# A change to a kernel

A Trainium2 kernel in Tile. Each change is traced through the code before it is run; then its result is given, and at the end why.

## The inputs

From the reference program:

~~~python
D_MODEL = 2048
BATCH = 1
SEQ = 256
DEPTH = 1
DEC_BATCH = 8
DEC_SEQ = 4
PAST_LEN = 2048
PAGE_SIZE = 128
MIX_WIDTH = D_MODEL
GLA_WIDTH = MIX_WIDTH // 2
HGRN_WIDTH = MIX_WIDTH - GLA_WIDTH
GLA_HEADS = 4
GLA_DK = GLA_WIDTH // 2 // GLA_HEADS
GLA_DV = GLA_WIDTH // GLA_HEADS
GLA_RANK = 16
GLA_TAU = 16.0
HGRN_EXPAND = 128
HGRN_HEADS = HGRN_WIDTH // HGRN_EXPAND
HGRN_DI = HGRN_WIDTH // HGRN_HEADS
D_FF = ((8 * D_MODEL // 3 + 255) // 256) * 256
CHUNK = 64
EPS = 1e-6
IN_SIZES = (GLA_HEADS * GLA_DK,
            GLA_HEADS * GLA_DK,
            GLA_WIDTH,
            GLA_RANK,
            GLA_WIDTH,
            HGRN_HEADS * HGRN_EXPAND,
            HGRN_HEADS * HGRN_EXPAND,
            HGRN_WIDTH,
            HGRN_WIDTH)
IN_WIDTH = sum(IN_SIZES)
kernel_name = "hymba_gla_hgrn2_macaron_step"
_drawn_inputs = setup_inputs
def setup_inputs(seed: int = 0) -> dict:
    key = jax.random.key(seed)
    ks = jax.random.split(key, 16)
    f32 = jnp.float32
    def nrm(k, shape, scale):
        return jax.random.normal(k, shape, f32) * scale
    return {
        "x_prompt": nrm(ks[0], (BATCH, SEQ, D_MODEL), 1.0),
        "x_sample": nrm(ks[1], (DEC_BATCH, DEC_SEQ, D_MODEL), 1.0),
        "state_gla": nrm(ks[2], (DEPTH, DEC_BATCH, GLA_HEADS, GLA_DK, GLA_DV), 1.0),
        "state_hgrn": nrm(ks[3], (DEPTH, DEC_BATCH, HGRN_HEADS, HGRN_EXPAND, HGRN_DI), 1.0),
        "norm_gains": 1.0 + nrm(ks[4], (DEPTH, 6, D_MODEL), 0.02),
        "ffn1_w_in": nrm(ks[5], (DEPTH, D_MODEL, 2 * D_FF), D_MODEL ** -0.5),
        "ffn1_w_out": nrm(ks[6], (DEPTH, D_FF, D_MODEL), D_FF ** -0.5),
        "ffn2_w_in": nrm(ks[7], (DEPTH, D_MODEL, 2 * D_FF), D_MODEL ** -0.5),
        "ffn2_w_out": nrm(ks[8], (DEPTH, D_FF, D_MODEL), D_FF ** -0.5),
        "mix_w_in": nrm(ks[9], (DEPTH, D_MODEL, IN_WIDTH), D_MODEL ** -0.5),
        "gla_w_gate_up": nrm(ks[10], (DEPTH, GLA_RANK, GLA_HEADS * GLA_DK), GLA_RANK ** -0.5),
        "gla_b_gate": nrm(ks[11], (DEPTH, GLA_HEADS * GLA_DK), 0.01),
        "gla_norm": 1.0 + nrm(ks[12], (DEPTH, GLA_DV), 0.02),
        "hgrn_gamma": nrm(ks[13], (DEPTH, HGRN_HEADS * HGRN_EXPAND), 0.1),
        "hgrn_norm": 1.0 + nrm(ks[14], (DEPTH, HGRN_DI), 0.02),
        "mix_w_out": nrm(ks[15], (DEPTH, MIX_WIDTH, D_MODEL), MIX_WIDTH ** -0.5),
    }
def setup_inputs(seed=0):
    import zlib
    import numpy as np
    out = dict(_drawn_inputs(seed))
    spreads = {}
    factors = {'gla_b_gate': 8.0, 'gla_norm': 5.893, 'hgrn_norm': 5.808}
    for name, (base, spread) in spreads.items():
        noise = np.random.default_rng([zlib.crc32(name.encode()), seed]).standard_normal(out[name].shape)
        drawn = base * np.exp(spread * noise) if base else spread * noise
        out[name] = __import__('jax').numpy.asarray(drawn.astype(out[name].dtype))
    for name, factor in factors.items():
        out[name] = (out[name] * factor).astype(out[name].dtype)
    return out
~~~

## The kernel

This version passes the check below. Parts that the changes do not touch are left out, as marked.

~~~python
import math
from contextlib import ExitStack
import concourse.bass as bass
import concourse.tile as tile
from concourse import mybir
from concourse.masks import make_identity
from concourse._compat import with_exitstack
F32 = mybir.dt.float32
F32R = mybir.dt.float32r
U8 = mybir.dt.uint8
AF = mybir.ActivationFunctionType
ALU = mybir.AluOpType
PSUM = bass.MemoryType.PSUM
P = 128
TP = 256
TS = 32
T = TP + TS
NB = 8
ST = 4
D = 2048
KT = D // P
DFF = 5632
CH = 512
NCH = DFF // CH
EPS = 1e-6
LEVELS = 8
QSCALE = 128.0 ** -0.5
RAW_BUFS = 3
HL_BUFS = 4
SCAN_LAG = 4
X_EARLY = 12
class Weights:
    def __init__(self, tc, rawp, hlp):
        self.tc, self.nc, self.rawp, self.hlp = tc, tc.nc, rawp, hlp
        self.srcs, self.raws, self.parts = [], {}, {}
        self.loaded = self.split = self.used = 0
        self.extra, self.extra_units = None, ()
        self.behind = None
    def begin_extra(self, pool, units):
        self.extra, self.extra_units = pool, units
    def add(self, src):
        self.srcs.append(src)
    def load(self):
        i, src = self.loaded, self.srcs[self.loaded]
        raw = self.rawp.tile([P, 1024], F32, name=f"raw{i}", tag="raw")
        if isinstance(src, list):
            for c, part in src:
                w = part.shape[2]
                self.nc.sync.dma_start(raw.rearrange("p (a b) -> p a b", b=512)[:, :, c:c + w], part)
        else:
            self.nc.sync.dma_start(raw.rearrange("p (a b) -> p a b", b=src.shape[2]), src)
        self.raws[i] = raw
        self.loaded += 1
    def fill(self):
        while self.loaded < min(len(self.srcs), self.split + RAW_BUFS):
            self.load()
    def part(self):
        for _ in self.pieces(1):
            pass
    def pieces(self, n):
        i = self.split
        raw = self.raws.pop(i)
        pool = self.extra if i in self.extra_units else self.hlp
        h = pool.tile([P, 1024], F32R, name=f"wh{i}", tag="wh")
        l = pool.tile([P, 1024], F32R, name=f"wl{i}", tag="wl")
        self.parts[i] = (h, l)
        self.split += 1
        for c in range(0, 1024, 1024 // n):
            c = slice(c, c + 1024 // n)
            i1 = self.nc.scalar.activation(h[:, c], raw[:, c], AF.Copy).ins
            i2 = self.nc.vector.tensor_tensor(l[:, c], raw[:, c], h[:, c].bitcast(F32), op=ALU.subtract).ins
            yield i1, i2
    def room(self):
        more = self.split in self.extra_units
        held = sum((i in self.extra_units) == more for i in range(self.used, self.split))
        return held < (2 if more else HL_BUFS)
    def ahead(self, most=99):
        if self.behind is not None:
            ins, self.behind = self.behind, None
            with self.tc.issue_after(ins):
                self.ahead(most)
            return
        self.fill()
        while self.split < len(self.srcs) and self.room() and most:
            self.part()
            self.fill()
            most -= 1
    def next(self):
        if self.used >= self.split:
            self.ahead()
        p = self.parts.pop(self.used)
        self.used += 1
        return p
@with_exitstack
def trunk_kernel(ctx, tc, x_prompt, x_sample, state_gla, state_hgrn, norm_gains, f1_in, f1_out, f2_in, f2_out,
# ... lines 96 to 98 left out
    V, S, G, PE = nc.vector, nc.scalar, nc.gpsimd, nc.tensor
    const = ctx.enter_context(tc.tile_pool(name="const", bufs=1))
    xpool = ctx.enter_context(tc.tile_pool(name="xpool", bufs=1))
    rawp = ctx.enter_context(tc.tile_pool(name="rawp", bufs=RAW_BUFS))
    hlp = ctx.enter_context(tc.tile_pool(name="hlp", bufs=HL_BUFS))
    mmp = ctx.enter_context(tc.tile_pool(name="mmp", bufs=5, space=PSUM))
    aux = ctx.enter_context(tc.tile_pool(name="aux", bufs=3, space=PSUM))
    sqp = ctx.enter_context(tc.tile_pool(name="sqp", bufs=2))
    colp = ctx.enter_context(tc.tile_pool(name="colp", bufs=2))
    tables = {AF.Exp: "natural_log_exp_and_others", AF.Ln: "natural_log_exp_and_others",
              AF.Sqrt: "sqrt_and_others", AF.Silu: "silu_and_others"}
    cur = {"set": None, "load": None, "users": []}
    def order(ins, before):
        tc.add_manual_dep(ins, before.name, mybir.DependencyInfo(mybir.DependencyClass.NoSync,
                                                                 mybir.DependencyReason.DATA), reason="act table")
    def act_set(func):
        if cur["set"] != tables[func]:
            ins = S.preload_act_table_set(tables[func]).ins
            for u in cur["users"]:
                order(ins, u)
            cur.update(set=tables[func], load=ins, users=[])
    def act(out, in_, func, **kw):
        act_set(func)
        ins = S.activation(out, in_, func, **kw).ins
        order(ins, cur["load"])
        cur["users"].append(ins)
        return ins
    def mmtile(name):
        return mmp.tile([P, 512], F32, name=name, tag="mm")
    def auxtile(name):
        return aux.tile([P, 512], F32, name=name, tag="aux")
    W = Weights(tc, rawp, hlp)
    def block_units(w, col, k0, nk, width=512):
        per = 1024 // width
        for k in range(k0, k0 + nk, per):
            W.add(w[k * P:(k + per) * P, col:col + width].rearrange("(k p) c -> p k c", p=P))
    def pair_units(w, col0, col1, nk):
        for k in range(0, nk, 2):
            W.add([(256 * i, w[k * P:(k + 2) * P, c:c + 256].rearrange("(k p) c -> p k c", p=P))
                   for i, c in enumerate((col0, col1))])
    def ffn_ops():
        ops = [("in", 0, 1)]
        for c in range(1, NCH - 1):
            ops += [("in", c, 1), ("out", c - 1, 1)]
        return ops + [("in", NCH - 1, 1), ("out", NCH - 2, 2)]
    def ffn_units(w_in, w_out):
        for kind, c, n in ffn_ops():
            if kind == "in":
                block_units(w_in, c * CH, 0, KT)
                block_units(w_in, DFF + c * CH, 0, KT)
            else:
                for o in range(4):
                    block_units(w_out, o * 512, 4 * c, 4 * n)
    HORDER = [("hfq", 0), ("hi", 0), ("hfq", 1), ("hi", 1), ("hfq", 2), ("hfq", 3)]
    def wider(n):
        return {i for i in range(n - 44, n + 4) if i // 2 % 3 == (n + 2) // 2 % 3}
    ffn_units(f1_in[0], f1_out[0])
    mixer_start = len(W.srcs)
    mi = mix_in[0]
    for g in range(2):
# ... lines 159 to 167 left out
    for o in range(4):
        block_units(mix_out[0], o * 512, 0, KT)
    ffn2_start = len(W.srcs)
    ffn_units(f2_in[0], f2_out[0])
    ident = const.tile([P, P], F32, name="ident")
    make_identity(nc, ident)
    onesD = const.tile([P, P], F32, name="onesD")
    G.memset(onesD, 1.0 / D)
    epst = const.tile([P, 1], F32, name="epst")
    G.memset(epst, EPS)
    gate = const.tile([P, 3], F32, name="gate")
    prm = const.tile([P, 111], F32, name="prm")
    hg1 = const.tile([P, 2 * KT], F32, name="hg1")
    lb = const.tile([P, 8], F32, name="lb")
    omlb = const.tile([P, 8], F32, name="omlb")
    AHEAD = 4
    UPDATED = 8
    EARLY = 4
    x = [xpool.tile([P, T], F32, name=f"x{k}") for k in range(KT)]
    y = [xpool.tile([P, T], F32, name=f"y{k}") for k in range(KT)]
    xh = [xpool.tile([P, T], F32R, name=f"xh{k}") for k in range(KT)]
    xl = [xpool.tile([P, T], F32R, name=f"xl{k}") for k in range(KT)]
    rt = xpool.tile([P, T], F32, name="rt")
    rp = xpool.tile([P, T], F32, name="rp")
    acc = xpool.tile([P, T], F32, name="acc")
    def gain(i, k):
        return prm[:, i * KT + k:i * KT + k + 1]
    def split_to(parts, src, col):
        i1 = S.activation(parts[0], src, AF.Copy, scale=col).ins
        i2 = V.scalar_tensor_tensor(parts[1], src, col, parts[0].bitcast(F32), op0=ALU.mult, op1=ALU.subtract).ins
        return i1, i2
    def split_x(gi, k):
        return split_to((xh[k], xl[k]), x[k], gain(gi, k))
    first = ExitStack()
    ldp = first.enter_context(tc.tile_pool(name="ld", bufs=4, side="right"))
    stage = ldp.tile([96, P], F32, name="stage", bufs=1)
    stage2 = ldp.tile([P, P], F32, name="stage2", bufs=1)
    G.memset(stage2, 0.0)
    S.dma_start(stage, norm_gains.rearrange("o g (k p) -> (o g k) p", p=P))
    G.dma_start(stage2[0:4, :], gla_b.rearrange("o (k p) -> (o k) p", p=P))
    G.dma_start(stage2[4:12, :], hgrn_gamma.rearrange("o (k p) -> (o k) p", p=P))
    G.dma_start(stage2[12:14, :], gla_norm.rearrange("o (k p) -> (o k) p", p=P))
    G.dma_start(stage2[14:15, :], hgrn_norm)
    xins = []
    for s in range(4):
        xin = ldp.tile([P, 3, 512], F32, name=f"xin{s}", tag="xin")
        V.memset(xin[:, 2, :], 0.0)
        nc.sync.dma_start(xin[:, 0:2, :], x_prompt[0, :, s * 512:(s + 1) * 512].rearrange("(t p) c -> p t c", p=P))
        nc.sync.dma_start(xin[0:TS, 2, :], x_sample[:, :, s * 512:(s + 1) * 512].rearrange("b t c -> (b t) c"))
        xins.append(xin)
        if s < RAW_BUFS:
            W.load()
    tp = auxtile("tp_prm")
    PE.transpose(tp[:, 0:96], stage, ident[0:96, 0:96])
    V.tensor_copy(prm[:, 0:96], tp[:, 0:96])
    def x_tile(k):
        s, c = k // 4, slice(k % 4 * P, (k % 4 + 1) * P)
        tp = auxtile(f"tp_x{k}")
        for t in range(2):
            PE.transpose(tp[:, t * P:(t + 1) * P], xins[s][:, t, c], ident)
        PE.transpose(tp[:, TP:TP + P], xins[s][:, 2, c], ident)
        if k % 2:
            S.activation(x[k], tp[:, 0:T], AF.Copy)
        else:
            V.tensor_copy(x[k], tp[:, 0:T])
        return split_x(0, k)
    pin = ()
    for k in range(AHEAD):
        if k % 2 == 0:
            unit = W.pieces(2)
        for part in (lambda: x_tile(k), lambda: next(unit)):
            with ExitStack() as es:
                for i in pin:
                    es.enter_context(tc.issue_after(i))
                pin = part()
        if k % 2 == 1:
            W.fill()
    def prm2():
        tp = auxtile("tp_prm2")
        PE.transpose(tp[:, 0:P], stage2, ident)
        V.tensor_copy(prm[:, 96:111], tp[:, 0:15])
    V.tensor_scalar(hg1[:, 0:KT], prm[:, 16:32], 0.5, None, op0=ALU.mult)
    V.tensor_scalar(hg1[:, KT:], prm[:, 80:96], 0.5, None, op0=ALU.mult)
    def lower_bounds():
        gam = prm[:, 100:108]
        V.tensor_tensor(lb, gam, gam, op=ALU.max)
        V.tensor_tensor(lb, gam, lb, op=ALU.subtract)
        act(lb, lb, AF.Exp)
        V.reciprocal(omlb, lb)
        V.tensor_tensor(omlb, lb, omlb, op=ALU.mult)
        V.tensor_tensor(lb, omlb, omlb, op=ALU.subtract)
        V.tensor_scalar(omlb, lb, -1.0, 1.0, op0=ALU.mult, op1=ALU.add)
    def sq_add(src, k, pool=0, late=KT, n=KT):
        sq = acc if k == 0 else sqp.tile([P, T], F32, name="sq", tag="sq")
        if k < late:
            ins = S.activation(sq, src, AF.Square).ins
        else:
            ins = V.tensor_tensor(sq, src, src, op=ALU.mult).ins
        if 0 < k < n:
            (G if k < pool else V).tensor_tensor(acc, acc, sq, op=ALU.add)
        return sq, ins
    def mean_cols(ms, parts, c0, c1, start):
        for i, part in enumerate(parts):
            for t, toks in enumerate(part):
                ins = PE.matmul(ms[:, c0 + t:c0 + t + 1], toks, onesD[:, 0:1], start=start and i + t == 0,
                                stop=i == len(parts) - 1, skip_group_check=True).ins
        rc = colp.tile([P, c1 - c0], F32, name="rc", tag="rc")
        act(rc, ms[:, c0:c1], AF.Sqrt, bias=epst)
        V.reciprocal(rc, rc)
        return rc, ins
    def spread(rc, name):
        ps = auxtile(name)
        for t in range(3):
            eye = ident if t < 2 else ident[:, P - TS:P]
            PE.matmul(ps[:, t * P:min(t * P + P, T)], rc[:, t:t + 1].broadcast_to([P, P]), eye, start=t == 0,
                      stop=True, skip_group_check=True)
        return ps
    def rstd(dst, parts, name):
        ms = auxtile(name)
        for i, part in enumerate(parts):
            PE.matmul(ms[:, 0:T], onesD, part, start=i == 0, stop=i == len(parts) - 1)
        act(dst, ms[:, 0:T], AF.Sqrt, bias=epst)
        return V.reciprocal(dst, dst).ins
    class PreNorm:
        def __init__(self, name, update, ahead):
            self.name, self.update, self.ahead, self.late = name, update, ahead, []
        def tick0(self, k):
            if k + self.ahead < KT:
                self.split = self.update(k + self.ahead)
        def tick1(self, k):
            if k < 8:
                with tc.issue_after(self.split[0]), tc.issue_after(self.split[1]):
                    for j in (2 * k, 2 * k + 1):
                        sq_add(x[j], j)
            if k == 9:
                ins = rstd(rt, (acc,), self.name)
                behind = [G.memset(gate[:, 0:1], 0.0).ins, V.tensor_copy(gate[:, 1:2], epst).ins,
                          S.activation(gate[:, 2:3], epst, AF.Copy).ins]
                with ExitStack() as es:
                    for i in behind:
                        order(i, ins)
                        es.enter_context(tc.issue_after(i))
                    for f in self.late:
                        f()
    class Fill:
        def __init__(self, pool, name, gains, gnext):
            self.gnext, self.name = gnext, name
            self.gains = pool.tile([P, EARLY], F32, name=f"{name}g")
            V.tensor_tensor(self.gains, gains[:, 0:EARLY], prm[:, gnext * KT:gnext * KT + EARLY], op=ALU.mult)
            self.tiles = [[[pool.tile([P, T], F32R, name=f"{name}{n}{p}{k}") for p in "hl"] for k in range(EARLY)]
                          for n in "xy"]
        def old(self):
            for k in range(EARLY):
                split_to(self.tiles[0][k], x[k], gain(self.gnext, k))
        def new(self, k):
            if k < EARLY:
                split_to(self.tiles[1][k], y[k], self.gains[:, k:k + 1])
        def products(self, mm, ps):
            self.ps = auxtile(self.name)
            n = 0
            for dst, parts in ((ps, self.tiles[0]), (self.ps[:, 0:T], self.tiles[1])):
                for k in range(EARLY):
                    for ready in mm(dst, k, parts[k], dst is not ps and k == EARLY - 1):
                        with ExitStack() as es:
                            if n >= 2:
                                es.enter_context(tc.issue_after(self.mean))
                            ready()
                        n += 1
                        if n == 8:
                            self.go()
        def scaled(self):
            self.sum = sqp.tile([P, T], F32, name="fsum", tag="pn")
            S.activation(self.sum, self.ps[:, 0:T], AF.Copy)
            V.tensor_tensor(self.sum, self.sum, self.scale[:, 0:T], op=ALU.mult)
        def total(self, ps):
            V.tensor_tensor(self.sum, self.sum, ps, op=ALU.add)
            return self.sum
    def post_norm(gcol, gnext, lasts, name, fill):
        parts = [[sq[:, c:c + P] for c in (0, P, T - P)] for sq in (acc, *(sq for sq, _ in lasts))]
        rc, fill.mean = mean_cols(auxtile(name), parts, 0, 3, True)
        with tc.issue_after(lasts[-1][1]):
            W.ahead(1)
        def update(k):
            V.tensor_tensor(y[k], y[k], fill.scale[:, 0:T], op=ALU.mult)
            ins = V.scalar_tensor_tensor(x[k], y[k], gcol(k), x[k], op0=ALU.mult, op1=ALU.add).ins
            return *split_x(gnext, k), ins
        def go():
            fill.scale = spread(rc, name + "s")
            for k in range(UPDATED):
                with ExitStack() as es:
                    if k == 1:
                        es.enter_context(tc.issue_after(ins[2]))
                    ins = update(k)
                if k == AHEAD:
                    W.behind = ins[0]
        fill.go = go
        return update
    def block(name, nk, rhs, evac, width=512, tick=None, tail=1, hold=False, most=99, fill=None):
        nf, per = width // P, 1024 // width
        nu = nk // per
        ps = [mmtile(f"{name}_{f}") for f in range(nf)]
        ws = [W.next() for _ in range(EARLY // per)] if fill else []
        def mm3(dst, w, f, k, parts, start, stop):
            c = (k % per) * width + f * P
            yield lambda: PE.matmul(dst, w[0][:, c:c + P], parts[0], start=start, stop=False)
            yield lambda: PE.matmul(dst, w[0][:, c:c + P], parts[1], start=False, stop=False)
            yield lambda: PE.matmul(dst, w[1][:, c:c + P], parts[0], start=False, stop=stop)
        def mm(w, f, k):
            if not fill or f or k >= EARLY:
                for ready in mm3(ps[f][:, 0:T], w, f, k, rhs(k), k == 0, k == nk - 1):
                    ready()
        if fill:
            fill.products(lambda dst, k, parts, stop: mm3(dst, ws[k // per], 0, k, parts, k == 0, stop), ps[0][:, 0:T])
        for u in range(nu - tail):
            w = ws.pop(0) if ws else W.next()
            for k in range(u * per, (u + 1) * per):
                for f in range(nf):
                    mm(w, f, k)
                if tick is not None:
                    tick(k)
            W.ahead(most)
            if fill and u == 5:
                fill.scaled()
        ws = [W.next() for _ in range(tail)]
        for f in range(nf):
            for k in range((nu - tail) * per, nk):
                mm(ws[k // per - (nu - tail)], f, k)
            evac(f, fill.total(ps[f][:, 0:T]) if fill and f == 0 else ps[f][:, 0:T])
        for k in range((nu - tail) * per, nk):
            if tick is not None:
                tick(k)
        if not hold:
            W.ahead()
    def xrhs(k):
        return xh[k], xl[k]
    def ffn(tag, gcol, gnext, pn, before, fill=None):
        final = gnext is None
        border = []
        with ExitStack() as pools:
            fp = pools.enter_context(tc.tile_pool(name=f"ffn{tag}", bufs=2))
            hid, final_tiles = {}, []
            def do_in(c):
                hh = fp.tile([P, 4, T], F32R, name=f"hh{tag}_{c}", tag="hh")
                hl = fp.tile([P, 4, T], F32R, name=f"hl{tag}_{c}", tag="hl")
                hid[c] = (hh, hl)
                gs = []
                def gate(g):
                    def run():
                        V.tensor_tensor(g, g, rt, op=ALU.mult)
                        act(g, g, AF.Silu)
                    return run
                def ev_gate(f, ps):
                    g = fp.tile([P, T], F32, name="g", tag="g", bufs=6)
                    gs.append(g)
                    if c == 0:
                        V.tensor_copy(g, ps)
                        pn.late.append(gate(g))
                    else:
                        V.tensor_tensor(g, ps, rt, op=ALU.mult)
                        act(g, g, AF.Silu)
                def ev_up(f, ps):
                    u = fp.tile([P, T], F32, name="u", tag="u", bufs=3)
                    V.tensor_tensor(u, ps, rt, op=ALU.mult)
                    V.tensor_tensor(u, u, gs[f], op=ALU.mult)
                    S.activation(hh[:, f, :], u, AF.Copy)
                    V.tensor_tensor(hl[:, f, :], u, hh[:, f, :].bitcast(F32), op=ALU.subtract)
                if c == 0:
                    block(f"gate{tag}_0", KT, xrhs, ev_gate, tick=pn.tick0, most=1 if final else 99, fill=fill)
                    before.close()
                    if not final:
                        border.append(Border(mixer_start, hg1, gnext))
                else:
                    block(f"gate{tag}_{c}", KT, xrhs, ev_gate)
                if final and c == 0:
                    last_pool()
                block(f"up{tag}_{c}", KT, xrhs, ev_up, tick=pn.tick1 if c == 0 else None)
            lasts, zs = [], []
            def last_pool():
                zp = pools.enter_context(tc.tile_pool(name="last", bufs=1, side="right", reuse_waits="tile"))
                for n in ("z", "x"):
                    final_tiles.append((zp.tile([P, 2, D], F32, name=f"{n}T"), zp.tile([P, D // 4], F32, name=f"{n}S"),
                                        zp.tile([P, 4, P], F32, name=f"{n}g")))
            def by_token(src, k, dst, _, group):
                tp = auxtile("tp_f")
                for t in range(2):
                    PE.transpose(tp[:, t * P:(t + 1) * P], src[:, t * P:(t + 1) * P], ident)
                S.activation(dst[:, :, k * P:(k + 1) * P], tp[:, 0:TP].rearrange("p (t c) -> p t c", c=P), AF.Copy)
            def samples(j, _, dst, group):
                tp = auxtile("tp_s")
                PE.transpose(tp[:, 0:P], group[:, j, :], ident)
                S.activation(dst[:, j * P:(j + 1) * P], tp[:, 0:P], AF.Copy)
            def do_out(c, n):
                hs = [hid.pop(c + i) for i in range(n)]
                if final:
                    zt, xt = final_tiles
                end = c + n == NCH
                if end:
                    act_set(AF.Sqrt)
                    if not final:
                        border[0].fill.old()
                for o in range(4):
                    def ev(f, ps):
                        k = 4 * o + f
                        if c == 0:
                            S.activation(y[k], ps, AF.Copy)
                        else:
                            V.tensor_tensor(y[k], ps, y[k], op=ALU.add)
                        if end:
                            m = KT - 1 if final else KT - 2
                            sq = sq_add(y[k], k, 0, m - 1, m)
                            if k >= m:
                                lasts.append(sq)
                            if not final:
                                border[0].fill.new(k)
                            else:
                                if k > 1:
                                    by_token(zs.pop(0), k - 2, *zt)
                                z = fp.tile([P, TP], F32, name="z", tag="u", bufs=3)
                                S.activation(z, y[k][:, 0:TP], AF.Copy, scale=gcol(k))
                                S.activation(zt[2][:, f, o * TS:(o + 1) * TS], y[k][:, TP:T], AF.Copy, scale=gcol(k))
                                zs.append(z)
                                if o == 3 and f:
                                    samples(f - 1, *zt)
                    block(f"out{tag}_{c}_{o}", 4 * n, lambda k: [t[:, k % 4, :] for t in hs[k // 4]], ev,
                          tail=2 if end and o == 3 else 1, hold=end and o == 3)
                    k = 4 * (c - 4) + o
                    if final and 0 <= k < KT:
                        G.tensor_copy(xt[2][:, k % 4, k // 4 * TS:(k // 4 + 1) * TS], x[k][:, TP:T])
                        if k >= KT - 4:
# ... lines 497 to 499 left out
            for kind, c, n in ffn_ops():
                do_out(c, n) if kind == "out" else do_in(c)
            if final:
                zt, xt = final_tiles
                def rest(s):
                    if s < 0:
                        by_token(zs.pop(0), KT - 2, *zt)
                        by_token(zs.pop(0), KT - 1, *zt)
                        samples(3, *zt)
                    elif 4 * s >= X_EARLY:
                        for k in range(4 * s, 4 * s + 4):
                            by_token(x[k], k, *xt)
# ... lines 512 to 514 left out
    def finish(last, rest, zt, xt):
        (zT, zS, _), (xT, xS, _) = zt, xt
        ms = auxtile("postf")
        rc, _ = mean_cols(ms, [[sq[:, t * P:(t + 1) * P] for t in range(2)] for sq in (acc, last)], 0, 2, True)
        four = []
        for sq in (acc, last):
            r = sqp.tile([P, 4, TS], F32, name="sq4", tag="pn")
# ... lines 522 to 524 left out
        rcs, _ = mean_cols(ms, four, 2, 3, False)
        def add(z, x, t):
            V.scalar_tensor_tensor(z, z, rc[:, t:t + 1] if t < 2 else rcs, x, op0=ALU.mult, op1=ALU.add)
# ... lines 528 to 538 left out
    def mixer(pn, border):
        with ExitStack() as mx:
            gp = mx.enter_context(tc.tile_pool(name="gp", bufs=2))
            cst = mx.enter_context(tc.tile_pool(name="cst", bufs=1))
            tmp = mx.enter_context(tc.tile_pool(name="tmp", bufs=2))
            sp = []
            def scan_pool():
                border.pools.close()
                sp.append(mx.enter_context(tc.tile_pool(name="scan", bufs=2, side="right", reuse_waits="tile")))
                for i in range(2):
                    its2.append(sp[0].tile([P, 256], F32, name=f"it{i}", bufs=1))
                    vs32.append(sp[0].tile([P, 512], F32, name=f"vs{i}", bufs=1))
                    qm.append(sp[0].tile([P, 9 * 64], F32R, name=f"qm{i}", bufs=1))
            ones = {dv: cst.tile([P, P], F32R, name=f"ones{dv}") for dv in (256, 128)}
            mk = cst.tile([P, 576], U8, name="mk")
            bmask = cst.tile([96, NB], F32, name="bmask")
            sel = cst.tile([P, TS], F32, name="sel")
            its2, vs32, qm = [], [], []
            aw, alr = y[KT - 2:], y[KT - 3]
            ahl = gp.tile([P, 32 * KT + 96], F32R, name="ahl", tag="V")
            Dg = cst.tile([P, 2, 2, P], F32, name="Dg")
            Ds = cst.tile([P, 2, TS], F32, name="Ds")
            Dflat = Dg.rearrange("p i a c -> p (i a) c")
            def setup():
                mi32 = sp[0].tile([P, 576], mybir.dt.int32, name="mi32", tag="E", bufs=3)
                bm32 = tmp.tile([96, NB], mybir.dt.int32, name="bm32", tag="qs")
                araw = tmp.tile([P, KT, 16], F32, name="araw", tag="ls")
# ... lines 566 to 588 left out
            pn.late.append(setup)
            def halves(t, h, right):
                v = t[:, :, 0:T if h <= 2 else TP].rearrange("p a (n two k) -> p a n two k", two=2, k=h)
                return v[:, :, :, 1 if right else 0, :]
            def group_tiles(nm):
                return {n: gp.tile([P, 2, T], F32, name=f"{n}_{nm}", tag=n) for n in ("q", "k", "pre")}
            def by_token(tp, src, src3):
                for t in range(2):
                    PE.transpose(tp[:, t * P:(t + 1) * P], src[:, t * P:(t + 1) * P], ident)
                PE.transpose(tp[0:96, TP:TP + P], src3, ident)
            def stack(dst, tp, low):
                S.activation(dst, tp[0:96, TP:TP + P], AF.Copy)
                r = slice(low, low + TS)
                V.tensor_tensor(dst[r, :], tp[r, TP:TP + P], dst[r, :].bitcast(F32), op=ALU.subtract)
            def vtiles(nm):
                vs32.append(vs32.pop(0))
                return (gp.tile([P, 2, 512], F32, name=f"V{nm}", tag="V"), vs32[-1],
                        gp.tile([96, 512], F32R, name=f"Vs{nm}", tag="Vs"))
            def ev_v(Vt, V32, Vs):
                def ev(f, ps):
                    vt = tmp.tile([P, TP + 96], F32, name="vt", tag="vt")
                    V.tensor_tensor(vt[:, 0:TP], ps[:, 0:TP], rt[:, 0:TP], op=ALU.mult)
                    V.tensor_tensor(vt[:, TP:].rearrange("p (n t) -> p n t", n=3),
                                    ps[:, TP:T].unsqueeze(1).broadcast_to([P, 3, TS]),
                                    rt[:, TP:T].unsqueeze(1).broadcast_to([P, 3, TS]), op=ALU.mult)
                    tp = auxtile("tp_v")
                    by_token(tp, vt, vt[:, TP:])
                    c = slice(f * P, (f + 1) * P)
                    S.activation(Vt[:, 0:2, c], tp[:, 0:TP].rearrange("p (t c) -> p t c", c=P), AF.Copy)
                    S.activation(V32[0:TS, c], tp[0:TS, TP:TP + P], AF.Copy)
                    stack(Vs[:, c], tp, TS)
                return ev
            def log_sigmoid(out, z):
                e = tmp.tile([P, T], F32, name="ls", tag="ls")
                S.activation(e, z, AF.Abs)
                act(e, e, AF.Exp, scale=-1.0)
                act(e, e, AF.Ln, bias=1.0)
                V.scalar_tensor_tensor(out, z, 0.0, e, op0=ALU.min, op1=ALU.subtract)
            def scan(d, Vt, V32, Vs, gla, ytile0, s0, sp_out, ss_out):
# ... lines 628 to 632 left out
                suf = sp[0].tile([P, 2, T], F32, name="suf", tag="suf", bufs=1)
                X = rp[:, 0:2 * P].rearrange("p (a c) -> p a c", c=P)
                loads = [(a, b0) for a in range(2) for b0 in range(0, NB, nb)]
                states = {}
                def load_state():
                    if loads:
                        a, b0 = loads.pop(0)
                        t = sp[0].tile([P, nb, dv], F32, name="s0", tag="s0", bufs=4)
                        nc.sync.dma_start(t, s0[b0:b0 + nb, a].rearrange("b p v -> p b v"))
                        states[a, b0] = t
                def own():
                    ps = auxtile("sc_d")
                    for i in range(2):
                        for a in range(2):
                            c = (i * 2 + a) * P
                            PE.matmul(ps[:, c:c + P], k[:, a, i * P:(i + 1) * P], q[:, a, i * P:(i + 1) * P],
                                      start=c == 0, stop=True, skip_group_check=True)
                    return ps
                def own_put(ps):
                    V.copy_predicated(Dflat, mk[:, 448:576].unsqueeze(1).broadcast_to([P, 4, P]),
                                      ps.rearrange("p (a c) -> p a c", c=P))
                def decay(lv):
                    h = 1 << lv
                    E = sp[0].tile([P, 2, T], F32, name=f"E{lv}", tag="E", bufs=3)
                    act(halves(E, h, True), halves(pre, h, True), AF.Exp, scale=ge)
                    if lv > 0:
                        act(halves(E, h, False), halves(suf, h, False), AF.Exp, scale=ge)
                    V.tensor_tensor(halves(E, h, True), halves(E, h, True), halves(q, h, True), op=ALU.mult)
                    if lv > 0:
                        V.tensor_tensor(halves(E, h, False), halves(E, h, False), halves(k, h, False), op=ALU.mult)
                    return E
                def sums(lv):
                    h = 1 << lv
                    def tot(right):
                        v = halves(pre, h, right)
                        return v[:, :, :, h - 1:h].broadcast_to(v.shape)
                    if lv == 0:
                        G.tensor_copy(halves(suf, h, False), halves(pre, h, True))
                        G.memset(halves(suf, h, True), 0.0)
                    else:
                        G.tensor_tensor(halves(suf, h, False), halves(suf, h, False), tot(True), op=ALU.add)
                    G.tensor_tensor(halves(pre, h, True), halves(pre, h, True), tot(False), op=ALU.add)
                def score(lv, E):
                    h = 1 << lv
                    L = E if lv > 0 else k
# ... lines 678 to 740 left out
                E = sp[0].tile([P, 2, T], F32, name="Ee", tag="E", bufs=3)
# ... lines 742 to 747 left out
                qs = tmp.tile([P, 2, TS], F32, name="qs", tag="qs")
# ... lines 749 to 759 left out
                def key_t(a):
                    tp = auxtile("tp_k")
                    by_token(tp, E[:, a, :], E3[:, a].rearrange("p n t -> p (n t)"))
                    return tp
                def key_e(a, tp):
                    kd = sp[0].tile([P, 2, P], F32, name="kd", tag="kd")
                    ks = sp[0].tile([96, P], F32R, name="ks", tag="ks")
                    V.tensor_copy(kd, tp[:, 0:TP].rearrange("p (t c) -> p t c", c=P))
                    stack(ks, tp, 2 * TS)
                    kds[a] = kd, ks
                def apart(a, b0):
                    src = kds[a][1] if gla else Vs[:, a * P:(a + 1) * P]
                    bd = sp[0].tile([96, nb, P], F32R, name="bd", tag="bd")
                    V.tensor_tensor(bd, src.bitcast(F32).unsqueeze(1).broadcast_to([96, nb, P]),
                                    bmask[:, b0:b0 + nb].unsqueeze(2).broadcast_to([96, nb, P]), op=ALU.mult)
                    bds[a, b0] = bd
# ... lines 776 to 788 left out
                def final(a):
                    kd, vc = kds[a][0], Vt[:, :, a * dv:(a + 1) * dv]
                    ps = auxtile("st")
                    for t in range(2):
                        PE.matmul(ps[:, 0:dv], kd[:, t, :], vc[:, t, :], start=t == 0, stop=t == 1)
                    st = tmp.tile([P, dv], F32, name="st", tag="st")
                    S.activation(st, ps[:, 0:dv], AF.Copy)
                    G.dma_start(sp_out[a], st)
                def halve(a, b0):
                    load_state()
                    s = states[a, b0]
                    for i in range(2):
                        hl = sp[0].tile([P, 512], F32R, name="hl", tag="hl")
                        v = hl.rearrange("p (b two c) -> p b two c", two=2, c=dv)
                        sv = s[:, i * nb // 2:(i + 1) * nb // 2, :]
                        S.activation(v[:, :, 0, :], sv, AF.Copy)
                        V.tensor_tensor(v[:, :, 1, :], sv, v[:, :, 0, :].bitcast(F32), op=ALU.subtract)
                        hls.setdefault((a, b0), []).append(hl)
# ... lines 807 to 827 left out
                def inter_a(a):
                    ss = pos[a][1]
                    its[a] = it = its2[a]
                    S.activation(it[0:2 * TS, 0:dv], ss[0:2 * TS, 0:dv], AF.Copy)
                    if not gla:
                        V.tensor_tensor(it[0:2 * TS, 0:dv], it[0:2 * TS, 0:dv], ss[0:2 * TS, dv:2 * dv], op=ALU.add)
                def inter_b(a):
                    for j in range(nv):
                        c0 = TP + j * TS
                        PE.matmul(pos[a][1][:, c0:c0 + TS], its[a][:, j * P:(j + 1) * P], sel, start=False, stop=True,
                                  skip_group_check=True)
                def norm_a(a):
                    for j in range(nv):
# ... lines 841 to 843 left out
                        sq = sqp.tile([P, T], F32, name="hsq", tag="sq")
# ... lines 845 to 848 left out
                    h = sqp.tile([P, T], F32R, name="nh", tag="pn")
                    l = sqp.tile([P, T], F32R, name="nl", tag="pn")
# ... lines 851 to 853 left out
                def norm_b(a):
                    mss[a] = auxtile("hms")
                    for j in range(2):
                        PE.matmul(mss[a][:, 0:T], ones[dv], sqs[a][j], start=j == 0, stop=j == 1)
                def norm_c(a):
                    r0 = tmp.tile([P, T], F32, name="r0", tag="lsg")
                    r1 = tmp.tile([P, T], F32, name="r1", tag="ls")
                    m = tmp.tile([P, T], F32, name="hm", tag="mx")
# ... lines 862 to 903 left out
            gens, later = [], []
            def tick(k=None):
                due = list(later)
                step(k)
                for f in due:
                    f.pop(0)()
                    if not f:
                        later.remove(f)
            def step(k):
                if k is not None and gens and gens[0][2] and k < SCAN_LAG:
                    return
                while gens:
                    try:
                        next(gens[0][1])
                        return
                    except StopIteration:
                        gens.pop(0)
            def written(i):
                while gens and gens[0][0] <= i or later and i == 9:
                    tick()
            def ev_gla(d, first):
                def ev(f, ps):
                    dst = d["q"][:, f, :] if f < 2 else d["k"][:, f - 2, :]
                    scale = QSCALE if f < 2 else 1.0
                    if first:
                        V.tensor_copy(dst, ps)
                        pn.late.append(lambda: V.scalar_tensor_tensor(dst, dst, scale, rt, op0=ALU.mult, op1=ALU.mult))
                    else:
                        V.scalar_tensor_tensor(dst, ps, scale, rt, op0=ALU.mult, op1=ALU.mult)
                return ev
            def a_lr():
                ps = mmtile("a_lr")
                for k in range(KT):
                    for i, m in enumerate(xrhs(k)):
                        PE.matmul(ps[:, 0:T], ahl[:, 32 * k:32 * k + P], m, start=k + i == 0, stop=k + i == KT)
                V.tensor_tensor(alr[0:32, :], ps[0:32, 0:T], rt[0:32, :], op=ALU.mult)
            def gla_decay(d, g):
                for f in range(2):
                    a = 2 * g + f
                    zp = auxtile("zp")
                    PE.matmul(zp[:, 0:T], aw[g][:, f * P:(f + 1) * P], alr, start=True, stop=True)
                    z = tmp.tile([P, T], F32, name="z", tag="z")
                    V.tensor_scalar(z, zp[:, 0:T], prm[:, 96 + a:97 + a], None, op0=ALU.add)
                    log_sigmoid(d["pre"][:, f, :], z)
            def ev_hgrn(d, g):
                def ev(f, ps):
                    z = tmp.tile([P, T], F32, name="z", tag="z")
                    ls = tmp.tile([P, T], F32, name="lsg", tag="lsg")
# ... lines 952 to 958 left out
                    m = tmp.tile([P, T], F32, name="mx", tag="mx")
# ... lines 960 to 968 left out
            for g in range(2):
# ... lines 970 to 975 left out
                if g == 0:
                    block("v0", KT, xrhs, ev_v(*vt), tick=pn.tick1)
                    lower_bounds()
                    a_lr()
                    gla_decay(d, g)
                else:
                    gla_decay(d, g)
                    block("v1", KT, xrhs, ev_v(*vt), tick=tick)
                gens.append((g, scan(d, *vt, True, 4 * g, state_gla[0][:, 2 * g:2 * g + 2],
                                     sgp[0, 0, 2 * g:2 * g + 2], sgs[0][:, 2 * g:2 * g + 2]), True))
            ds, vts = {}, {}
            for kind, g in HORDER:
                if kind == "hi":
                    written(g)
                    vts[g] = vtiles(f"h{g}")
                    block(f"hi{g}", KT, xrhs, ev_v(*vts[g]), tick=tick)
                else:
                    written(g)
                    ds[g] = group_tiles(f"h{g}")
                    block(f"hfq{g}", KT, xrhs, ev_hgrn(ds[g], g), tick=tick)
                for j in list(ds):
                    if j // 2 in vts:
                        c = slice((j % 2) * 256, (j % 2 + 1) * 256)
                        vt, v32, vs = vts[j // 2]
                        gens.append((2 + j, scan(ds.pop(j), vt[:, :, c], v32[:, c], vs[:, c], False, 8 + 2 * j,
                                                 state_hgrn[0][:, 2 * j:2 * j + 2], shp[0, 0, 2 * j:2 * j + 2],
                                                 shs[0][:, 2 * j:2 * j + 2]), kind == "hfq"))
            def ev_gate(n):
                def ev(f, ps):
                    t = 4 * n + f
                    z = tmp.tile([P, T], F32, name="z", tag="z")
                    V.tensor_tensor(z, ps, rt, op=ALU.mult)
                    if n < 2:
                        s = tmp.tile([P, T], F32, name="lsg", tag="lsg")
# ... lines 1010 to 1017 left out
            def split_y(t):
                S.activation(xh[t], y[t], AF.Copy)
                V.tensor_tensor(xl[t], y[t], xh[t].bitcast(F32), op=ALU.subtract)
            def tick_silu(k):
                if k == 13:
                    written(9)
                    act_set(AF.Silu)
                else:
                    tick(k)
            def tick_last(k):
                if k < 12:
                    split_y(k)
            for n in range(4):
                block(f"gate{n}", KT, xrhs, ev_gate(n), tick=(tick, tick, tick_silu, tick_last)[n])
            for t in range(12, KT):
                split_y(t)
            act_set(AF.Sqrt)
        lasts = []
        border = Border(ffn2_start, prm[:, 3 * KT:], 4)
        border.fill.old()
        for o in range(4):
            def ev(f, ps):
                k = 4 * o + f
                S.activation(y[k], ps, AF.Copy)
                sq = sq_add(y[k], k, 0, KT - 2, KT - 2)
                border.fill.new(k)
                if k >= KT - 2:
                    lasts.append(sq)
            block(f"mo{o}", KT, xrhs, ev, tail=2 if o == 3 else 1, hold=o == 3)
        return post_norm(lambda k: gain(3, k), 4, lasts, "postm", border.fill), border
    class Border:
        def __init__(self, n, gains, gnext):
            self.pools = ExitStack()
            W.begin_extra(self.pools.enter_context(tc.tile_pool(name=f"hx{gnext}", bufs=2, side="right")), wider(n))
            self.fill = Fill(self.pools.enter_context(tc.tile_pool(name=f"fl{gnext}", bufs=1, side="right")),
                             f"fill{gnext}", gains, gnext)
    pn = PreNorm("pre1", x_tile, AHEAD)
    pn.late.append(prm2)
    u, border = ffn(1, lambda k: hg1[:, k:k + 1], 2, pn, first)
    u, border = mixer(PreNorm("pre2", u, UPDATED), border)
    ffn(2, lambda k: hg1[:, KT + k:KT + k + 1], None, PreNorm("pre3", u, UPDATED), border.pools, border.fill)
_INS = ["x_prompt", "x_sample", "state_gla", "state_hgrn", "norm_gains", "ffn1_w_in", "ffn1_w_out", "ffn2_w_in",
        "ffn2_w_out", "mix_w_in", "gla_w_gate_up", "gla_b_gate", "gla_norm", "hgrn_gamma", "hgrn_norm", "mix_w_out"]
_OUTS = [(1, 256, 2048), (8, 4, 2048), (1, 1, 4, 128, 256), (1, 1, 8, 128, 128), (1, 8, 4, 128, 256),
         (1, 8, 8, 128, 128)]
def _masks():
    import numpy as np
    m = np.zeros((128, 584), np.int32)
    s = np.arange(128)[:, None]
    for lv in range(7):
        t = np.array([t for t in range(128) if (t >> lv) & 1])[None, :]
        m[:, lv * 64:(lv + 1) * 64] = (s >> lv) == (t >> lv) - 1
    m[:, 448:576] = np.eye(128)
    m[0:96, 576:] = (s[0:96] % 32 >> 2) == np.arange(8)[None, :]
    return m
def kernel(**inputs):
    import numpy as _np
    import concourse.bacc as _bacc
    import concourse.tile as _tile
    from concourse import mybir as _mybir
    from concourse.bass_utils import run_bass_kernel_spmd as _run
    nc = _bacc.Bacc("TRN2", target_bir_lowering=False, num_devices=1)
    arrays, args = {}, []
    for name in _INS + ["masks"]:
        a = _masks() if name == "masks" else _np.ascontiguousarray(inputs[name])
        arrays[f"in_{name}_dram"] = a
        args.append(nc.dram_tensor(f"in_{name}_dram", a.shape, _mybir.dt.from_np(a.dtype), kind="ExternalInput").ap())
    for i, shape in enumerate(_OUTS):
        args.append(nc.dram_tensor(f"out_{i}_dram", shape, _mybir.dt.float32, kind="ExternalOutput").ap())
    with _tile.TileContext(nc) as tc:
        trunk_kernel(tc, *args)
    r = _run(nc, [arrays], core_ids=[0])
    return tuple(r.results[0][f"out_{i}_dram"] for i in range(len(_OUTS)))
~~~

## The check

Each version is built for the chip and then run in the instruction-level simulator with its race detector on. The run must end, and the outputs must be finite and agree with the reference within bounds. A version can fail by a data race, a semaphore race, a deadlock, NaN or inf, wrong values, a read of memory that it has not written, or a refusal by the build. The simulator fills memory that was never written with NaN and refuses most reads of bytes that still belong to an earlier tile. Tile gives a tile its slot at its first write; tiles of one tag take their slots in the order in which the code first writes them, while other ready work may be reordered; a deadlock over slots is found when the kernel is built.

## Change 1, to the kernel above

~~~diff
--- before.py
+++ after.py
@@ -28,6 +28,7 @@
 RAW_BUFS = 3
 HL_BUFS = 4
 SCAN_LAG = 4
+WARM = 7
 X_EARLY = 12
 class Weights:
     def __init__(self, tc, rawp, hlp):
@@ -51,6 +52,13 @@
             self.nc.sync.dma_start(raw.rearrange("p (a b) -> p a b", b=src.shape[2]), src)
         self.raws[i] = raw
         self.loaded += 1
+    def load_row(self, k):
+        if k == 0:
+            self.raws[self.loaded] = self.rawp.tile([P, 1024], F32, name=f"raw{self.loaded}", tag="raw")
+        w = self.srcs[self.loaded].shape[2]
+        self.nc.sync.dma_start(self.raws[self.loaded][:, k * w:(k + 1) * w], self.srcs[self.loaded][:, k, :])
+        if (k + 1) * w == 1024:
+            self.loaded += 1
     def fill(self):
         while self.loaded < min(len(self.srcs), self.split + RAW_BUFS):
             self.load()
@@ -180,6 +188,7 @@
     hg1 = const.tile([P, 2 * KT], F32, name="hg1")
     lb = const.tile([P, 8], F32, name="lb")
     omlb = const.tile([P, 8], F32, name="omlb")
+    FIRST = 2
     AHEAD = 4
     UPDATED = 8
     EARLY = 4
@@ -199,7 +208,7 @@
     def split_x(gi, k):
         return split_to((xh[k], xl[k]), x[k], gain(gi, k))
     first = ExitStack()
-    ldp = first.enter_context(tc.tile_pool(name="ld", bufs=4, side="right"))
+    ldp = first.enter_context(tc.tile_pool(name="ld", bufs=8, side="right"))
     stage = ldp.tile([96, P], F32, name="stage", bufs=1)
     stage2 = ldp.tile([P, P], F32, name="stage2", bufs=1)
     G.memset(stage2, 0.0)
@@ -208,46 +217,65 @@
     G.dma_start(stage2[4:12, :], hgrn_gamma.rearrange("o (k p) -> (o k) p", p=P))
     G.dma_start(stage2[12:14, :], gla_norm.rearrange("o (k p) -> (o k) p", p=P))
     G.dma_start(stage2[14:15, :], hgrn_norm)
+    warm = auxtile("warm")
+    for _ in range(WARM):
+        PE.matmul(warm[:, 0:P], onesD, onesD, start=True, stop=True)
     xins = []
-    for s in range(4):
-        xin = ldp.tile([P, 3, 512], F32, name=f"xin{s}", tag="xin")
-        V.memset(xin[:, 2, :], 0.0)
-        nc.sync.dma_start(xin[:, 0:2, :], x_prompt[0, :, s * 512:(s + 1) * 512].rearrange("(t p) c -> p t c", p=P))
-        nc.sync.dma_start(xin[0:TS, 2, :], x_sample[:, :, s * 512:(s + 1) * 512].rearrange("b t c -> (b t) c"))
+    def load_x(j):
+        xin = ldp.tile([P, 3, TP], F32, name=f"xin{j}", tag="xin")
+        (V if j == 0 else G).memset(xin[:, 2, :], 0.0)
+        c = slice(j * TP, (j + 1) * TP)
+        nc.sync.dma_start(xin[:, 0:2, :], x_prompt[0, :, c].rearrange("(t p) c -> p t c", p=P))
+        nc.sync.dma_start(xin[0:TS, 2, :], x_sample[:, :, c].rearrange("b t c -> (b t) c"))
         xins.append(xin)
-        if s < RAW_BUFS:
-            W.load()
+    load_x(0)
+    W.load_row(0)
+    W.load_row(1)
+    load_x(1)
+    W.load()
+    load_x(2)
+    W.load()
+    load_x(3)
+    load_x(4)
     tp = auxtile("tp_prm")
     PE.transpose(tp[:, 0:96], stage, ident[0:96, 0:96])
     V.tensor_copy(prm[:, 0:96], tp[:, 0:96])
     def x_tile(k):
-        s, c = k // 4, slice(k % 4 * P, (k % 4 + 1) * P)
+        xin, c = xins[k // 2], slice(k % 2 * P, (k % 2 + 1) * P)
         tp = auxtile(f"tp_x{k}")
         for t in range(2):
-            PE.transpose(tp[:, t * P:(t + 1) * P], xins[s][:, t, c], ident)
-        PE.transpose(tp[:, TP:TP + P], xins[s][:, 2, c], ident)
-        if k % 2:
-            S.activation(x[k], tp[:, 0:T], AF.Copy)
-        else:
-            V.tensor_copy(x[k], tp[:, 0:T])
-        return split_x(0, k)
-    pin = ()
-    for k in range(AHEAD):
-        if k % 2 == 0:
-            unit = W.pieces(2)
-        for part in (lambda: x_tile(k), lambda: next(unit)):
-            with ExitStack() as es:
-                for i in pin:
-                    es.enter_context(tc.issue_after(i))
-                pin = part()
+            PE.transpose(tp[:, t * P:(t + 1) * P], xin[:, t, c], ident)
+        PE.transpose(tp[:, TP:TP + P], xin[:, 2, c], ident)
+        ins = split_to((xh[k], xl[k]), tp[:, 0:T], gain(0, k))
+        with tc.issue_after(ins[0]), tc.issue_after(ins[1]):
+            if k % 2:
+                S.activation(x[k], tp[:, 0:T], AF.Copy)
+            else:
+                V.tensor_copy(x[k], tp[:, 0:T])
+        return ins
+    unit = []
+    def x_first(k):
+        ins = x_tile(k)
+        if k < 4:
+            if k % 2 == 0:
+                unit.append(W.pieces(2))
+            with tc.issue_after(ins[0]), tc.issue_after(ins[1]):
+                ins = next(unit[-1])
         if k % 2 == 1:
+            if k >= 5:
+                W.ahead(1)
             W.fill()
+            if k // 2 + 4 < KT // 2:
+                load_x(k // 2 + 4)
+        return ins
+    for k in range(FIRST):
+        x_first(k)
     def prm2():
         tp = auxtile("tp_prm2")
         PE.transpose(tp[:, 0:P], stage2, ident)
         V.tensor_copy(prm[:, 96:111], tp[:, 0:15])
-    V.tensor_scalar(hg1[:, 0:KT], prm[:, 16:32], 0.5, None, op0=ALU.mult)
-    V.tensor_scalar(hg1[:, KT:], prm[:, 80:96], 0.5, None, op0=ALU.mult)
+        V.tensor_scalar(hg1[:, 0:KT], prm[:, 16:32], 0.5, None, op0=ALU.mult)
+        V.tensor_scalar(hg1[:, KT:], prm[:, 80:96], 0.5, None, op0=ALU.mult)
     def lower_bounds():
         gam = prm[:, 100:108]
         V.tensor_tensor(lb, gam, gam, op=ALU.max)
@@ -292,8 +320,8 @@
         def __init__(self, name, update, ahead):
             self.name, self.update, self.ahead, self.late = name, update, ahead, []
         def tick0(self, k):
-            if k + self.ahead < KT:
-                self.split = self.update(k + self.ahead)
+            for j in range(k + self.ahead, min(KT, k + self.ahead + 1)):
+                self.split = self.update(j)
         def tick1(self, k):
             if k < 8:
                 with tc.issue_after(self.split[0]), tc.issue_after(self.split[1]):
@@ -432,7 +460,7 @@
                     S.activation(hh[:, f, :], u, AF.Copy)
                     V.tensor_tensor(hl[:, f, :], u, hh[:, f, :].bitcast(F32), op=ALU.subtract)
                 if c == 0:
-                    block(f"gate{tag}_0", KT, xrhs, ev_gate, tick=pn.tick0, most=1 if final else 99, fill=fill)
+                    block(f"gate{tag}_0", KT, xrhs, ev_gate, tick=pn.tick0, most=1 if final else 0, fill=fill)
                     before.close()
                     if not final:
                         border.append(Border(mixer_start, hg1, gnext))
@@ -1051,7 +1079,7 @@
             W.begin_extra(self.pools.enter_context(tc.tile_pool(name=f"hx{gnext}", bufs=2, side="right")), wider(n))
             self.fill = Fill(self.pools.enter_context(tc.tile_pool(name=f"fl{gnext}", bufs=1, side="right")),
                              f"fill{gnext}", gains, gnext)
-    pn = PreNorm("pre1", x_tile, AHEAD)
+    pn = PreNorm("pre1", x_first, FIRST)
     pn.late.append(prm2)
     u, border = ffn(1, lambda k: hg1[:, k:k + 1], 2, pn, first)
     u, border = mixer(PreNorm("pre2", u, UPDATED), border)
~~~

### Trace

1. Hunks in order.
 - `WARM = 7`: a constant.
 - `load_row`: writes one 512-column half of a `raw` tile, and moves `loaded` after the last half.
 - `FIRST = 2`: a constant.
 - `ldp` bufs 4 to 8, with `xin` shrunk to `[P, 3, TP]`.
 - Warm matmuls: one `aux` tile, seven writes of columns 0:128.
 - `load_x(j)` and the new prologue order: tag `xin`, list `xins`, sync DMAs.
 - `x_tile`: indexes `xins[k // 2]`; splits straight from PSUM, then copies to `x[k]`.
 - `x_first`: `W.pieces`, `W.ahead(1)`, `W.fill`, `load_x`.
 - `prm2`: now also holds the two writes of `hg1`.
 - `tick0`: a one-trip loop.
 - `most` for the first gate block: 99 to 0.
 - `PreNorm("pre1", x_first, FIRST)`.

2. `load_row`. Unit 0 comes from `block_units` with width 512, so its source is `[P, 2, 512]` and `w = 512`. Trip k=0 creates raw0 and writes columns 0:512. Trip k=1 writes 512:1024, reaches 1024 and sets `loaded = 1`. Two `W.load()` calls follow, so `loaded = 3`: three raws in three slots. Every byte of raw0 is written before `pieces` reads it.

3. Space of `ld`. Before: 4 × 3 × 512 × 4 = 24,576 bytes. After: 8 × 3 × 256 × 4 = 24,576 bytes. No growth.

4. Warm matmuls. Do they read unset data? `G.memset(onesD, 1.0 / D)` is traced earlier and Tile orders it. The output is 128 fp32 columns in one bank, and each has `start=True`. Nothing reads `warm`; its slot frees after the last matmul, and `aux` has three. `tp_prm` and `tp_x0` take the other two.

5. `x_tile` operands. `scalar_tensor_tensor` takes `tp` from PSUM, `col` as a pointer scalar in SBUF and `parts[0]` in SBUF. The Trainium skill's PSUM page allows VectorE one PSUM tensor input, and this has one. ScalarE and VectorE both read the same `tp` bank; that page says two engines on one bank at once collide, but Tile's dependencies serialize same-bank pairs. The `issue_after` edges run from the split to the copy, each on one engine, so there is no cycle. `x[k]` holds the same transposed value as before.

6. Weight units in the first gate block with `most=0`. Prologue: `x_first(0)` and `x_first(1)` take both pieces of unit 0, so `split = 1`.
 - u=0: `W.next()` takes unit 0. `tick0(0)` runs `x_first(2)`, which opens unit 1 (`split = 2`); `tick0(1)` runs `x_first(3)` for its second half. Trip u=1 finds k=2,3 and unit 1 ready.
 - Middle, u=2: `tick0(3)` ran `x_first(5)`, whose `W.ahead(1)` split unit 2. Ready.
 - Last: `tick0(13)` runs `x_first(15)`, splitting unit 7, and the tail's `W.next()` finds it.
 `W.ahead(0)` only fills raws. `hlp` never holds more than four units, so no slot shortage arises.

7. `load_x` calls by hand. The prologue calls 0, 1, 2, 3 and 4, so `len(xins) = 5`. Then `x_first(k)` for odd k calls `load_x(k // 2 + 4)` while that is below 8: k=1 gives `load_x(4)`, k=3 gives 5, k=5 gives 6, k=7 gives 7, and k=9 gives 8, which is skipped. So chunk 4 is loaded twice, and `xins` ends with nine entries: 0,1,2,3,4,4,5,6,7.

8. Who reads those entries? `xins[k // 2]`: k=8,9 read entry 4, chunk 4, right. k=10,11 read entry 5, which is chunk 4 again instead of 5. k=12,13 get chunk 5, and k=14,15 get chunk 6. Thus `x[10]` to `x[15]` hold the wrong columns of the prompt and the samples. Every output depends on them, so the values are finite but wrong.

9. Does the ninth `xin` tile hang? It reuses the slot of the first, whose readers are the transposes of k=0 and k=1, long issued by `x_first(7)`. No cycle there. The last tile is written and never read.

10. `hg1`: who writes it before its first read? Its two `V.tensor_scalar` lines stood in the prologue; they are now inside `prm2`. `prm2` is called only through `pn.late.append(prm2)`, and `late` runs in `tick1` at `if k == 9`. `tick1` is passed by `block(f"up{tag}_{c}", ..., tick=pn.tick1 if c == 0 else None)`.

11. Readers of `hg1`. In `do_in(0)`, after `block(f"gate{tag}_0", ...)` and before `block(f"up{tag}_{c}", ...)`, stands `border.append(Border(mixer_start, hg1, gnext))`. `Border.__init__` builds `Fill(...)`, whose constructor issues at once `V.tensor_tensor(self.gains, gains[:, 0:EARLY], prm[:, gnext * KT:...], op=ALU.mult)` with `gains = hg1`. So `hg1[:, 0:4]` is read in program order before any write to it.

12. Could Tile's reordering put the write first? Dependencies are taken from program order. The read sees no earlier write, and the later `V.tensor_scalar(hg1[:, 0:KT], ...)` is at most a write after that read. Nothing places the write ahead, and a tile gets its slot only at its first write, so at the read `hg1` has no contents. The other operand, `prm[:, 32:36]`, is covered by `V.tensor_copy(prm[:, 0:96], ...)` in the prologue. The fault is `hg1` alone, on every schedule.

13. Remaining places. `tick0`'s loop gives one j per tick, as before; for `pre2`, `range(k + 8, min(16, k + 9))` stops at k=7. `self.split` from `x_first(15)` is a two-tuple, which `tick1` indexes with 0 and 1. Parts of `do_out` and `ffn` are left out and do not decide this.

14. Weighing. Two faults are certain: the misplaced chunks (step 8), which show only when outputs are compared, and the read of `hg1` before its write (step 11), which is met in the first FFN or already at the build. The second comes first. The forecast is a read of never-written memory; a slot deadlock at the build would be its other possible face.

Verdict before the run: it reads memory that it has not written, or goes out of bounds (chance of passing: 2 in 100).

### Result

The version read memory that it had not written, or went out of bounds.

~~~text
RuntimeError: Attempt to read data for sbuf tensor hg1_90 (id: 11) accessed memory that's uninitialized
~~~

## Trying a fix

Step 11 found it: the tensor `hg1_90` in the message is `hg1`, read by the `Fill` constructor before the deferred writes of step 10. The repair issues both writes right after `prm2`'s definition. The duplicate `load_x(4)` of steps 7 and 8 goes too.

~~~diff
--- before.py
+++ after.py
@@ -237,5 +237,4 @@
     W.load()
     load_x(3)
-    load_x(4)
     tp = auxtile("tp_prm")
     PE.transpose(tp[:, 0:96], stage, ident[0:96, 0:96])
@@ -275,6 +274,6 @@
         PE.transpose(tp[:, 0:P], stage2, ident)
         V.tensor_copy(prm[:, 96:111], tp[:, 0:15])
-        V.tensor_scalar(hg1[:, 0:KT], prm[:, 16:32], 0.5, None, op0=ALU.mult)
-        V.tensor_scalar(hg1[:, KT:], prm[:, 80:96], 0.5, None, op0=ALU.mult)
+    V.tensor_scalar(hg1[:, 0:KT], prm[:, 16:32], 0.5, None, op0=ALU.mult)
+    V.tensor_scalar(hg1[:, KT:], prm[:, 80:96], 0.5, None, op0=ALU.mult)
     def lower_bounds():
         gam = prm[:, 100:108]
~~~

Both halves of `hg1` now follow the copy into `prm[:, 0:96]` and precede `Border`. `x_first` appends chunks 4 to 7 at k=1, 3, 5 and 7, each before its first use at k=8, 10, 12 and 14; eight `xin` tiles fill eight slots. The weight units still arrive in time. What remains is a fault in left-out lines or in the new scheduling edges, which seems unlikely. Chance of passing: 88 in 100.

The patched version passed the check.

The run confirms that the patched version passes the whole check; it was not run on a chip. The patch cures both faults, though neither hunk was tested alone. It gives up the deferral of the `hg1` scalings and the fifth `xin` load ahead of the first transposes: chunk 4 is now requested by `x_first(1)`, after `W.fill()`. By the code the scalings could also stand just before `border.append(Border(mixer_start, hg1, gnext))` (not run).

## Why change 1 failed

The rule comes from the check and the code: bytes must be written before they are read, and dependencies follow traced order. In the kernel before the change both `V.tensor_scalar` lines stood in the prologue, ahead of `ffn`, and needed only `prm[:, 0:96]`.

By the code a chip would be harmed too: `self.gains` would be formed from whatever bytes lay there and scale `y[0]` to `y[3]` in `Fill.new` (not run).

The trace in hindsight. The forecast was right, and by the real cause. Steps 10 to 12 decided it: the writers of `hg1` followed into `pn.late`, then its reader in `Fill`. These steps hold on recount.

The result settles step 14's doubt: the build went through and the run stopped at the read, so no slot deadlock arose.

The second fault, steps 7 and 8, holds on recount too. The patched version does not have it, since without the prologue's `load_x(4)` the tiles come in the order 0 to 7. The failing run stopped at the read of `hg1`, so the effect of the misplaced chunks was never shown by a run. No deciding step rested on left-out lines.

To carry over. When a write is moved into a deferred callback, find when the callback list is run and check that every reader, including constructors that issue instructions at once, is traced after that point.
